# A change to a kernel

A Trainium2 kernel in Tile. Each change is traced through the code before it is run; then its result is given, and at the end why.

## The inputs

From the reference program:

~~~python
D_MODEL = 1024
BATCH = 1
SEQ = 512
DEPTH = 2
CHUNK = 64
N_META = 16
Q_BLOCK = 128
DIFF_HEADS = 4
DIFF_HEAD_DIM = 64
DIFF_V_DIM = 2 * DIFF_HEAD_DIM
FOX_HEADS = 8
FOX_HEAD_DIM = 64
DIFF_QK_W = DIFF_HEADS * 2 * DIFF_HEAD_DIM
DIFF_V_W = DIFF_HEADS * DIFF_V_DIM
FOX_W = FOX_HEADS * FOX_HEAD_DIM
EVEN_IN_W = 2 * DIFF_QK_W + DIFF_V_W + 3 * FOX_W + FOX_HEADS
EVEN_MIX_W = DIFF_V_W + FOX_W
RET_HEADS = 4
RET_QK_DIM = D_MODEL // RET_HEADS
RET_V_DIM = 2 * RET_QK_DIM
RET_QK_W = RET_HEADS * RET_QK_DIM
RET_V_W = RET_HEADS * RET_V_DIM
RET_IN_W = 2 * RET_QK_W + 2 * RET_V_W
D_FF = 4 * D_MODEL
N_EVEN = (DEPTH + 1) // 2
N_ODD = DEPTH // 2
DEEPNORM_ALPHA = (2 * DEPTH) ** 0.25
DEEPNORM_BETA = (8 * DEPTH) ** -0.25
LN_EPS = 1e-5
RMS_EPS = 1e-6
kernel_name = "hybrid_diff_fox_retention_deepnorm"
F32 = jnp.float32
_drawn_inputs = setup_inputs
def setup_inputs(seed: int = 0) -> dict:
    key = jax.random.key(seed)
    ks = jax.random.split(key, 13)
    def nrm(k, shape, scale):
        return jax.random.normal(k, shape, F32) * scale
    beta = DEEPNORM_BETA
    x = nrm(ks[0], (BATCH, SEQ, D_MODEL), 1.0)
    meta_tokens = nrm(ks[1], (N_META, D_MODEL), 1.0)
    even_col_scale = jnp.concatenate([
        jnp.ones((2 * DIFF_QK_W,), F32), jnp.full((DIFF_V_W,), beta, F32),
        jnp.ones((2 * FOX_W,), F32), jnp.full((FOX_W,), beta, F32),
        jnp.ones((FOX_HEADS,), F32)])
    even_w_in = nrm(ks[2], (N_EVEN, D_MODEL, EVEN_IN_W), D_MODEL ** -0.5) * even_col_scale
    even_f_bias = jnp.linspace(1.0, 6.0, FOX_HEADS, dtype=F32) + nrm(ks[3], (N_EVEN, FOX_HEADS), 0.1)
    diff_lambda = nrm(ks[4], (N_EVEN, 4, DIFF_HEAD_DIM), 0.1)
    diff_subln_g = 1.0 + nrm(ks[5], (N_EVEN, DIFF_V_DIM), 0.02)
    even_w_out = nrm(ks[6], (N_EVEN, EVEN_MIX_W, D_MODEL), EVEN_MIX_W ** -0.5 * beta)
    ret_col_scale = jnp.concatenate([
        jnp.ones((2 * RET_QK_W,), F32), jnp.full((RET_V_W,), beta, F32), jnp.ones((RET_V_W,), F32)])
    ret_w_in = nrm(ks[7], (N_ODD, D_MODEL, RET_IN_W), D_MODEL ** -0.5) * ret_col_scale
    ret_w_out = nrm(ks[8], (N_ODD, RET_V_W, D_MODEL), RET_V_W ** -0.5 * beta)
    ln_g = 1.0 + nrm(ks[9], (DEPTH, 2, D_MODEL), 0.02)
    ln_b = nrm(ks[10], (DEPTH, 2, D_MODEL), 0.02)
    ffn_w1 = nrm(ks[11], (DEPTH, D_MODEL, D_FF), D_MODEL ** -0.5 * beta)
    ffn_w2 = nrm(ks[12], (DEPTH, D_FF, D_MODEL), D_FF ** -0.5 * beta)
    return {"x": x, "meta_tokens": meta_tokens, "even_w_in": even_w_in, "even_f_bias": even_f_bias,
            "diff_lambda": diff_lambda, "diff_subln_g": diff_subln_g, "even_w_out": even_w_out,
            "ret_w_in": ret_w_in, "ret_w_out": ret_w_out, "ln_g": ln_g, "ln_b": ln_b,
            "ffn_w1": ffn_w1, "ffn_w2": ffn_w2}
def setup_inputs(seed=0):
    import zlib
    import numpy as np
    out = dict(_drawn_inputs(seed))
    spreads = {}
    factors = {'diff_lambda': 24.458, 'diff_subln_g': 8.0, 'even_f_bias': 3.433}
    for name, (base, spread) in spreads.items():
        noise = np.random.default_rng([zlib.crc32(name.encode()), seed]).standard_normal(out[name].shape)
        drawn = base * np.exp(spread * noise) if base else spread * noise
        out[name] = __import__('jax').numpy.asarray(drawn.astype(out[name].dtype))
    for name, factor in factors.items():
        out[name] = (out[name] * factor).astype(out[name].dtype)
    return out
~~~

## The kernel

This version passes the check below.

~~~python
import math
from contextlib import ExitStack
import concourse.bass as bass
import concourse.tile as tile
from concourse import mybir
from concourse._compat import with_exitstack
F32 = mybir.dt.float32
F32R = mybir.dt.float32r
AF = mybir.ActivationFunctionType
ALU = mybir.AluOpType
AX = mybir.AxisListType
P = 128
D = 1024
KT = D // P
SEQ = 512
META = 16
L = SEQ + META
HALF = L // 2
STACK = 6 * META
CHUNK = 64
DIFF_HEADS = 4
FOX_HEADS = 8
RET_HEADS = 4
DFF = 4096
NG = 4
ALPHA = math.sqrt(2.0)
LAM_INIT = 0.8 - 0.6 * math.exp(0.0)
LN_EPS = 1e-5
RMS_EPS = 1e-6
BIG = 1.0e30
SQ_SCALE = 2.0 ** -40
N_STAG = 6
N_PRE = 3
LAST_SPLIT = 256
AHEAD = 4
MEAN_AT, VAR_AT = 0, 2
GROUP = 2
RET_GROUP = 2
RET_VAR = 0
SQ_AT = 0
POWER_AT = 1
NORM_AT = 2
ON_ACT = 1
DLAG = 1
FLAG = 1
GATE = mybir.DependencyInfo(mybir.DependencyClass.NoSync, mybir.DependencyReason.SCHED_ONLY)
def weight_plan():
    plan = []
    qa, ka, va, qb, kb, vb = (512 * i for i in range(6))
    def wide(name, c0):
        for kk in range(4):
            plan.append(("B", name, 0, 256 * kk, c0))
    def tall(name, c0, r0=0):
        plan.append(("A", name, 0, r0, c0))
    wide("even_w_in", va)
    for p in range(8):
        q0, k0 = (qa + P * p, ka + P * p) if p < 4 else (qb + P * (p - 4), kb + P * (p - 4))
        if p == 4:
            wide("even_w_in", vb)
        tall("even_w_in", q0)
        tall("even_w_in", k0)
    for f in range(KT):
        tall("even_w_out", P * f)
    def mlp(layer):
        def up(g, f):
            plan.append(("A", "ffn_w1", layer, 0, D * g + P * f))
        def down(g, f):
            plan.append(("A", "ffn_w2", layer, D * g, P * f))
        for f in range(8):
            up(0, f)
        for g in range(NG):
            if g + 1 < NG:
                up(g + 1, 0)
                up(g + 1, 1)
            for f in range(KT):
                down(g, f)
            if g + 1 < NG:
                for f in range(2, 8):
                    up(g + 1, f)
    mlp(0)
    def ret_qk(h):
        for base in (0, 1024):
            for t in range(2):
                tall("ret_w_in", base + 256 * h + P * t)
    ret_qk(0)
    for h in range(RET_HEADS):
        wide("ret_w_in", 2048 + 512 * h)
        for t in range(4):
            tall("ret_w_in", 4096 + 512 * h + P * t)
        if h + 1 < RET_HEADS:
            ret_qk(h + 1)
        if h % 2:
            for c in range(4):
                for g in (h - 1, h):
                    plan.append(("C", "ret_w_out", 0, 512 * g, 256 * c))
    mlp(1)
    return plan
@with_exitstack
def kernel_body(
    ctx: ExitStack,
    tc: tile.TileContext,
    x: bass.AP,
    w: bass.AP,
    wfb: bass.AP,
    fbias: bass.AP,
    lamv: bass.AP,
    subln: bass.AP,
    lnp: bass.AP,
    c_nb: bass.AP,
    c_fm: bass.AP,
    c_rd: bass.AP,
    c_rm: bass.AP,
    c_id: bass.AP,
    c_mb: bass.AP,
    c_sel: bass.AP,
    c_e4: bass.AP,
    out: bass.AP,
):
    nc = tc.nc
    act, dve, pe = nc.scalar, nc.vector, nc.tensor
    plan = weight_plan()
    cpool = ctx.enter_context(tc.tile_pool(name="cpool", bufs=1))
    upool = ctx.enter_context(tc.tile_pool(name="upool", bufs=44))
    rpool = ctx.enter_context(tc.tile_pool(name="rpool", bufs=3))
    spool = ctx.enter_context(tc.tile_pool(name="spool", bufs=64))
    ps_mm = ctx.enter_context(tc.tile_pool(name="ps_mm", bufs=2, space=bass.MemoryType.PSUM))
    ps_s = ctx.enter_context(tc.tile_pool(name="ps_s", bufs=4, space=bass.MemoryType.PSUM))
    def both(dt=F32, name="u"):
        return upool.tile([P, 2, L], dt, tag="u", name=name)
    def two(dt=F32, name="u"):
        t = both(dt, name)
        return t[:, 0, :], t[:, 1, :]
    def flat(dt, name):
        return both(dt, name).rearrange("p a b -> p (a b)")[:, :1024]
    def bank(name="bank"):
        return ps_s.tile([P, 512], F32, tag="s", name=name)
    def two_banks(name="mm"):
        return ps_mm.tile([P, 2, 512], F32, tag="mm", name=name)
    def small(shape, name="sm"):
        return spool.tile(shape, F32, tag="sm", name=name)
    def f(t):
        return t.bitcast(F32)
    def dup(t, n):
        return t.rearrange("p (o n) -> p o n", o=1).broadcast_to([P, 2, n])
    def use_log_exp(after=None):
        if after is None:
            act.preload_act_table_set("natural_log_exp_and_others")
        else:
            with tc.issue_after(after.ins):
                act.preload_act_table_set("natural_log_exp_and_others")
    queue = {"next": 0, "used": 0, "ready": [], "open": None}
    marks = {}
    def prepare():
        i = queue["next"]
        if i == len(plan):
            return
        queue["next"] += 1
        raw = rpool.tile([P, 1024], F32, tag="raw", name="raw")
        load = nc.sync.dma_start(out=raw, in_=w[i])
        if i - AHEAD in marks:
            tc.add_manual_dep(load.ins, marks[i - AHEAD], GATE, reason="weights on time")
        wh, wl = flat(F32R, "wh"), flat(F32R, "wl")
        act.copy(out=wh, in_=raw)
        dve.tensor_tensor(out=wl, in0=raw, in1=f(wh), op=ALU.subtract)
        queue["ready"].append((wh, wl))
    def weights(kind, ahead=2):
        while queue["next"] < min(len(plan), queue["used"] + 1 + ahead):
            prepare()
        assert plan[queue["used"]][0] == kind
        queue["open"] = queue["used"]
        queue["used"] += 1
        wh, wl = queue["ready"].pop(0)
        k, n = {"A": (8, P), "B": (2, 512), "C": (4, 256)}[kind]
        return tuple(t.rearrange("p (k n) -> p k n", k=k, n=n) for t in (wh, wl))
    PASSES = ((0, 0), (0, 1), (1, 0))
    def product(outs, pairs, lo=0, hi=None):
        hi = len(pairs) if hi is None else hi
        for k in range(lo, hi):
            lhs, rhs = pairs[k]
            for i, (a, b) in enumerate(PASSES):
                for dst, sel in outs:
                    mm = pe.matmul(dst, lhsT=lhs[a], rhs=sel(rhs[b]), start=k == 0 and i == 0,
                                   stop=k == len(pairs) - 1 and i == 2)
                    if queue["open"] is not None:
                        marks[queue["open"]] = mm.ins.name
                        queue["open"] = None
    def cols(c0, n):
        return lambda t: t[:, c0:c0 + n]
    def stationary(wt, k):
        return [wt[0][:, k, :], wt[1][:, k, :]]
    def dense_parts(wt, xs, span):
        c0, n = span
        pairs = [[stationary(wt, k), xs[k]] for k in range(len(xs))]
        if n == L:
            ps = two_banks()
            outs = [(ps[:, 0, :HALF], cols(0, HALF)), (ps[:, 1, :HALF], cols(HALF, HALF))]
            return ps[:, :, :HALF], outs, pairs
        ps = bank()
        return ps[:, :n], [(ps[:, :n], cols(c0, n))], pairs
    def dense(wt, xs, span):
        ps, outs, pairs = dense_parts(wt, xs, span)
        product(outs, pairs)
        return ps
    def dense_steps(wt, xs, span, size, done):
        ps, outs, pairs = dense_parts(wt, xs, span)
        for lo in range(0, len(pairs), size):
            product(outs, pairs, lo, lo + size)
            if lo + size < len(pairs):
                yield
        done(ps)
    def run_all(steps):
        for _ in steps:
            pass
    def on(t, span):
        c0, n = span
        v = t[:, c0:c0 + n]
        if n == L:
            v = v.rearrange("p (a b) -> p a b", a=2)
        return v
    ident = cpool.tile([P, P], F32, name="ident")
    ones = cpool.tile([P, P], F32, name="ones")
    lnp_sb = cpool.tile([P, 4, 2, KT], F32, name="lnp_sb")
    sub_sb = cpool.tile([P, 1], F32, name="sub_sb")
    lam = cpool.tile([P, 1], F32, name="lam")
    fb_sb = cpool.tile([FOX_HEADS, 1], F32, name="fb_sb")
    mb_sb = cpool.tile([META, 16, META], F32, name="mb_sb")
    sm_d = cpool.tile([META, 8, META], F32, name="sm_d")
    sm_f = cpool.tile([META, 8, META], F32, name="sm_f")
    e4_sb = cpool.tile([P, 4, 4], F32, name="e4_sb")
    wfb_sb = cpool.tile([P, KT, FOX_HEADS], F32, name="wfb_sb")
    wfb_h = cpool.tile([P, KT, FOX_HEADS], F32R, name="wfb_h")
    hm = cpool.tile([P, KT, STACK], F32R, name="hm")
    km = cpool.tile([P, 2, 2, STACK], F32R, name="km")
    wfb_l = cpool.tile([P, KT, FOX_HEADS], F32R, name="wfb_l")
    FULL = (0, L)
    use_log_exp()
    def split(src, dst=None, rows=slice(0, P), n=L):
        src = src[:, :n]
        h, l = dst or two(F32R, "s")
        act.copy(out=h[rows, :n], in_=src)
        dve.tensor_tensor(out=l[rows, :n], in0=src, in1=f(h)[rows, :n], op=ALU.subtract)
        return h, l
    def split_span(ps, span, scale=1.0, dst=None):
        h, l = dst or two(F32R, "s")
        act.activation(out=on(h, span), in_=ps, func=AF.Copy, scale=scale)
        if scale == 1.0:
            dve.tensor_tensor(out=on(l, span), in0=ps, in1=on(f(h), span), op=ALU.subtract)
        else:
            dve.scalar_tensor_tensor(out=on(l, span), in0=ps, scalar=scale, in1=on(f(h), span),
                                     op0=ALU.mult, op1=ALU.subtract)
        return h, l
    xs = []
    for j in range(KT // 2):
        raw = both(F32, "xf")
        for i in range(2):
            nc.sync.dma_start(out=raw[:, i, :], in_=x[2 * j + i])
        for i in range(2):
            xs.append(split(raw[:, i, :]))
        prepare()
    lv_sb, b4_sb = two(F32, "lv_b4")
    lv_sb = lv_sb[:, :256].rearrange("p (a b) -> p a b", a=4)
    b4_sb = b4_sb[:, :512].rearrange("p (a b) -> p a b", a=4)
    sel = two(F32, "sel") + two(F32, "sel")[:1]
    nb = two(F32, "nb") + two(F32, "nb")
    fm = two(F32, "fm")[0]
    dve.memset(ones, 1.0)
    def load_constants():
        for h in range(DIFF_HEADS):
            nc.sync.dma_start(out=nb[h], in_=c_nb[h])
        nc.sync.dma_start(out=mb_sb, in_=c_mb)
        nc.sync.dma_start(out=lv_sb, in_=lamv)
        nc.sync.dma_start(out=ident, in_=c_id)
        nc.sync.dma_start(out=wfb_sb, in_=wfb)
        nc.sync.dma_start(out=fb_sb, in_=fbias)
        for j in range(3):
            nc.sync.dma_start(out=sel[j][0:FOX_HEADS, :512], in_=c_sel[j])
        nc.sync.dma_start(out=fm, in_=c_fm)
        nc.sync.dma_start(out=e4_sb, in_=c_e4[:, :16].rearrange("p (a b) -> p a b", a=4))
        nc.sync.dma_start(out=b4_sb[0:4], in_=c_e4[0:4, 16:].rearrange("p (a b) -> p a b", a=4))
        nc.sync.dma_start(out=sub_sb, in_=subln)
        nc.sync.dma_start(out=lnp_sb, in_=lnp)
    def split_stack(src, low, n):
        t = two(F32R, "st")[0]
        act.copy(out=t[:STACK, :n], in_=src)
        rows = slice(32 * low, 32 * low + 32)
        dve.tensor_tensor(out=t[rows, :n], in0=src[rows, :], in1=f(t)[rows, :n], op=ALU.subtract)
        return t
    BLOCKS = [(META + P * t, P) for t in range(4)] + [(0, META)]
    def value_block(xs, wts, t, dst=None):
        c0, n = BLOCKS[t]
        ps = bank("v_ps")
        for k in range(KT):
            for i, (a, b) in enumerate(PASSES):
                pe.matmul(ps[:n, :], lhsT=xs[k][b][:, c0:c0 + n], rhs=wts[k // 2][a][:, k % 2, :],
                          start=k == 0 and i == 0, stop=k == KT - 1 and i == 2)
        return split(ps[:n, :], dst=dst, rows=slice(0, n), n=512)
    def meta_value_block(wts):
        ps = bank("v_ps")
        for k in range(KT):
            for a in range(2):
                pe.matmul(ps[:STACK, :], lhsT=hm[:, k, :], rhs=wts[k // 2][a][:, k % 2, :], start=k == 0 and a == 0,
                          stop=k == KT - 1 and a == 1)
        return split_stack(ps[:STACK, :], 2, 512)
    def value_streamed(xs):
        accs = [bank("v_ps") for _ in range(4)] + [two_banks("vm_ps")[:, 0, :]]
        for k in range(KT):
            if k % 2 == 0:
                wt = weights("B", ahead=3)
            for t, (c0, n) in enumerate(BLOCKS):
                for i, (a, b) in enumerate(PASSES):
                    pe.matmul(accs[t][:n, :], lhsT=xs[k][b][:, c0:c0 + n], rhs=wt[a][:, k % 2, :],
                              start=k == 0 and i == 0, stop=k == KT - 1 and i == 2)
        return [split(accs[t][:n, :], rows=slice(0, n), n=512) for t, (c0, n) in enumerate(BLOCKS)]
    va = value_streamed(xs)
    load_constants()
    def q_steps(size, into):
        return dense_steps(weights("A"), xs, FULL, size,
                           lambda ps: into.append(split_span(ps, FULL, scale=-0.125)))
    def k_steps(size, into):
        return dense_steps(weights("A"), xs, FULL, size, lambda ps: into.append(split_span(ps, FULL)))
    def lam_terms():
        prod = two(F32, "prod")[0][:, :64]
        dots = [small([P, 1], "dot") for _ in range(2)]
        for i in range(2):
            dve.tensor_tensor_reduce(out=prod, in0=lv_sb[:, 2 * i, :], in1=lv_sb[:, 2 * i + 1, :], scale=1.0,
                                     scalar=0.0, op0=ALU.mult, op1=ALU.add, accum_out=dots[i])
            act.activation(out=dots[i], in_=dots[i], func=AF.Exp)
        dve.scalar_tensor_tensor(out=lam, in0=dots[0], scalar=LAM_INIT, in1=dots[1], op0=ALU.add, op1=ALU.subtract)
    R8 = slice(0, FOX_HEADS)
    def forget_sums():
        act.copy(out=wfb_h, in_=wfb_sb)
        dve.tensor_tensor(out=wfb_l, in0=wfb_sb, in1=f(wfb_h), op=ALU.subtract)
        ps = two_banks("fb_ps")
        product([(ps[R8, 0, :HALF], cols(0, HALF)), (ps[R8, 1, :HALF], cols(HALF, HALF))],
                [((wfb_h[:, k, :], wfb_l[:, k, :]), xs[k]) for k in range(KT)])
        z, e, t, r = (v[R8] for v in two(F32, "fz") + two(F32, "ft"))
        dve.tensor_scalar(out=z.rearrange("p (a b) -> p a b", a=2), in0=ps[R8, :, :HALF], scalar1=fb_sb,
                          scalar2=None, op0=ALU.add)
        dve.scalar_tensor_tensor(out=e, in0=z, scalar=-1.0, in1=z, op0=ALU.mult, op1=ALU.max)
        act.activation(out=e, in_=e, func=AF.Exp, scale=-1.0)
        dve.tensor_scalar(out=t, in0=e, scalar1=1.0, scalar2=None, op0=ALU.add)
        dve.tensor_scalar(out=r, in0=t, scalar1=-1.0, scalar2=None, op0=ALU.add)
        dve.tensor_tensor(out=e, in0=e, in1=r, op=ALU.subtract)
        act.activation(out=t, in_=t, func=AF.Ln)
        act.activation(out=r, in_=t, func=AF.Exp, scale=-1.0)
        dve.tensor_tensor(out=e, in0=e, in1=r, op=ALU.mult)
        dve.tensor_tensor(out=t, in0=t, in1=e, op=ALU.add)
        dve.scalar_tensor_tensor(out=z, in0=z, scalar=0.0, in1=t, op0=ALU.min, op1=ALU.subtract)
        dve.memset(r, 1.0)
        cum = two(F32, "cum")[0][R8]
        dve.tensor_tensor_scan(out=cum, data0=r, data1=z, initial=0.0, op0=ALU.mult, op1=ALU.add)
        one = two(F32R, "one")[0]
        act.copy(out=one[R8], in_=r)
        return [t[R8] for t in split(cum, rows=R8)] + [one[R8]]
    def forget_rows(srcs):
        selr = two(F32R, "selr") + two(F32R, "selr")[:1]
        for j in range(3):
            act.copy(out=selr[j][R8, :512], in_=sel[j][R8, :512])
        table = []
        for g in range(2):
            sides = two(F32R, "rows")
            for side in range(2):
                ps = two_banks("rows_ps")
                m = 2 * g + side
                for b in range(2):
                    for j in range(3):
                        pe.matmul(ps[:, b, :HALF], lhsT=selr[j][R8, P * m:P * m + P],
                                  rhs=srcs[j][:, b * HALF:b * HALF + HALF], start=j == 0, stop=j == 2)
                act.copy(out=on(sides[side], FULL), in_=ps[:, :, :HALF])
            table.append(sides)
        return table
    def score_tile(q, k, rows, i, bias, fox, e):
        keys, c0 = META + P * (i + 1), META + P * i
        segs = [(0, keys)] if keys <= 512 else [(0, HALF), (HALF, HALF)]
        init = 3.0e38
        for k0, n in segs:
            ps = bank("s_ps")
            ops = [(q[a][rows, c0:c0 + P], k[b][rows, k0:k0 + n]) for a, b in PASSES]
            if fox is not None:
                (fq, fk), base = fox
                ops.append((fq[base:base + 32, c0:c0 + P], fk[base:base + 32, k0:k0 + n]))
            for j, (lhs, rhs) in enumerate(ops):
                pe.matmul(ps[:, :n], lhsT=lhs, rhs=rhs, start=j == 0, stop=j == len(ops) - 1)
            off = P * (3 - i) + k0
            low = small([P, 1], "low")
            dve.tensor_tensor_reduce(out=e[:, k0:k0 + n], in0=ps[:, :n], in1=bias[:, off:off + n], scale=1.0,
                                     scalar=init, op0=ALU.add, op1=ALU.min, accum_out=low)
            init = low
        s = small([P, 1], "sum")
        act.activation(out=e, in_=e, func=AF.Exp, bias=init, scale=-1.0, accum_out=s)
        return s
    def key_tiles(tiles):
        return [tiles[0][:, :META + P], tiles[0][:, META + P:2 * META + 3 * P], tiles[1][:, :META + 3 * P], tiles[2]]
    def meta_scores(q, k, rows, fox, slot, into):
        ps = bank("sm_ps")
        ops = [(q[a][rows, :META], k[b][rows, :META]) for a, b in PASSES]
        if fox is not None:
            (fq, fk), base = fox
            ops.append((fq[base:base + 32, :META], fk[base:base + 32, :META]))
        for j, (lhs, rhs) in enumerate(ops):
            pe.matmul(ps[:META, :META], lhsT=lhs, rhs=rhs, start=j == 0, stop=j == len(ops) - 1)
        dve.tensor_tensor(out=into[:, slot % 8, :], in0=ps[:META, :META], in1=mb_sb[:, slot, :], op=ALU.add)
    def turn(ps_list):
        banks = [[(0, i) for i in range(4)], [(1, 1), (1, 2), (1, 3), (3, 3)], [(2, 2), (2, 3)]]
        turned = []
        for blocks in banks:
            ps = bank("t_ps")
            for c, (j, i) in enumerate(blocks):
                pe.transpose(out=ps[:, P * c:P * c + P], in_=ps_list[i][:, META + P * j:META + P * j + P],
                             identity=ident)
            n = P * len(blocks)
            turned.append(split(ps[:, :n], n=n))
        ps = bank("t_ps")
        for i in range(4):
            pe.transpose(out=ps[:META, P * i:P * i + P], in_=ps_list[i][:, :META], identity=ident)
        turned.append(split(ps[:META, :512], rows=slice(0, META), n=512))
        return turned
    def mix_values(turned, v, vc0, ps):
        spans = [(0, 0, P, 0, 512, 0), (1, 1, P, 0, 384, 128), (2, 2, P, 0, 256, 256), (1, 3, P, 384, 128, 384),
                 (3, 4, META, 0, 512, 0)]
        stacked = not isinstance(v[4], tuple)
        if stacked:
            spans = spans[:4]
        for s, (src, blk, rows, s0, n, o0) in enumerate(spans):
            for i, (a, b) in enumerate(PASSES):
                pe.matmul(ps[:, o0:o0 + n], lhsT=v[blk][a][:rows, vc0:vc0 + P], rhs=turned[src][b][:rows, s0:s0 + n],
                          start=s == 0 and i == 0, stop=s == 4 and i == 2)
        if stacked:
            pe.matmul(ps, lhsT=v[4][:STACK, vc0:vc0 + P], rhs=turned[3][:STACK, :512], start=False, stop=True)
    os_ = [None] * KT
    od_t = [both(F32, "od") for _ in range(2)]
    od = [od_t[h // 2][:, h % 2, :] for h in range(4)]
    def diff_scores(h, q, k, filler):
        pools = [two(F32, "e") for _ in range(3)]
        maps = [key_tiles([t[m] for t in pools]) for m in range(2)]
        sums = {}
        def finish(i):
            e0, e1 = maps[0][i], maps[1][i]
            r0, r1 = small([P, 1], "r"), small([P, 1], "r")
            dve.reciprocal(out=r1, in_=sums[i, 1])
            if ON_ACT:
                dve.tensor_tensor(out=r1, in0=r1, in1=lam, op=ALU.mult)
                act.activation(out=e1, in_=e1, func=AF.Copy, scale=r1)
            else:
                dve.tensor_scalar(out=e1, in0=e1, scalar1=r1, scalar2=lam, op0=ALU.mult, op1=ALU.mult)
            dve.reciprocal(out=r0, in_=sums[i, 0])
            dve.scalar_tensor_tensor(out=e0, in0=e0, scalar=r0, in1=e1, op0=ALU.mult, op1=ALU.subtract)
        for i in range(4):
            for m in (1, 0):
                sums[i, m] = score_tile(q, k, slice(64 * m, 64 * m + 64), i, nb[h], None, maps[m][i])
                if m == DLAG and i:
                    finish(i - 1)
            next(filler, None)
        finish(3)
        for m in range(2):
            meta_scores(q, k, slice(64 * m, 64 * m + 64), None, 2 * h + m, sm_d)
        return maps[0]
    def diff_mix(h, turned):
        ps = bank("o_ps")
        mix_values(turned, va, P * h, ps)
        act.copy(out=od[h][:, META:], in_=ps)
    def meta_softmax(s, n):
        mn, sm, rs = (small([META, 8], nm)[:, :n] for nm in ("mmn", "msm", "mrs"))
        wide = lambda t: t.rearrange("p (a o) -> p a o", o=1).broadcast_to([META, n, META])
        dve.tensor_reduce(out=mn, in_=s, axis=AX.X, op=ALU.min)
        dve.tensor_tensor(out=s, in0=s, in1=wide(mn), op=ALU.subtract)
        act.activation(out=s, in_=s, func=AF.Exp, scale=-1.0)
        dve.tensor_reduce(out=sm, in_=s, axis=AX.X, op=ALU.add)
        dve.reciprocal(out=rs, in_=sm)
        dve.tensor_tensor(out=s, in0=s, in1=wide(rs), op=ALU.mult)
    def meta_turn(p, n):
        ps = bank("mt_ps")
        for i in range(n):
            pe.transpose(out=ps[:META, META * i:META * i + META], in_=p[:, i, :], identity=ident[:META, :META])
        return split(ps[:META, :META * n], rows=slice(0, META), n=META * n)
    def diff_meta_probs():
        meta_softmax(sm_d, 8)
        pairs = sm_d.rearrange("p (h m) k -> p h m k", m=2)
        dve.tensor_scalar(out=pairs[:, :, 1, :], in0=pairs[:, :, 1, :], scalar1=lam[:META], scalar2=None, op0=ALU.mult)
        pm = two(F32, "pm")[0][:META, :64].rearrange("p (a b) -> p a b", a=4)
        dve.tensor_tensor(out=pm, in0=pairs[:, :, 0, :], in1=pairs[:, :, 1, :], op=ALU.subtract)
        return pm
    def diff_meta_mix(pm):
        pt = meta_turn(pm, 4)
        ps = bank("mo_ps")
        for h in range(4):
            for i, (a, b) in enumerate(PASSES):
                pe.matmul(ps[:, META * h:META * h + META], lhsT=va[4][a][:META, P * h:P * h + P],
                          rhs=pt[b][:META, META * h:META * h + META], start=i == 0, stop=i == 2)
        for j in range(2):
            act.copy(out=od_t[j][:, :, :META],
                     in_=ps[:, 2 * META * j:2 * META * j + 2 * META].rearrange("p (a b) -> p a b", a=2))
    R4 = slice(0, 4)
    def diff_squares():
        sqs = [both(F32, "sq") for _ in range(2)]
        for sq, od in zip(sqs, od_t):
            dve.tensor_scalar(out=sq, in0=od, scalar1=2.0 ** 100, scalar2=-2.0 ** 100, op0=ALU.min, op1=ALU.max)
            act.activation(out=sq, in_=sq, func=AF.Square, scale=SQ_SCALE)
        return sqs
    def diff_power(sqs):
        ms = two_banks("ms_ps")
        for j, sq in enumerate(sqs):
            for i in range(2):
                h = 2 * j + i
                for b in range(2):
                    pe.matmul(ms[R4, b, :HALF], lhsT=e4_sb[:, h, :], rhs=sq[:, i, b * HALF:b * HALF + HALF],
                              start=h == 0, stop=h == 3)
        m, k, r, u = (v[R4] for v in two(F32, "m4") + two(F32, "r4"))
        dve.tensor_scalar(out=m.rearrange("p (a b) -> p a b", a=2), in0=ms[R4, :, :HALF], scalar1=2.0 ** 60,
                          scalar2=RMS_EPS * SQ_SCALE * SQ_SCALE, op0=ALU.min, op1=ALU.add)
        dve.tensor_scalar(out=k, in0=m, scalar1=2.0 ** 41, scalar2=None, op0=ALU.is_lt)
        use_log_exp(act.activation(out=u, in_=m, func=AF.Sqrt))
        dve.reciprocal(out=r, in_=u)
        newton(r, m, u)
        dve.tensor_tensor(out=r, in0=r, in1=k, op=ALU.mult)
        dve.tensor_scalar(out=sub_sb, in0=sub_sb, scalar1=(1.0 - LAM_INIT) * SQ_SCALE, scalar2=None, op0=ALU.mult)
        return r
    def diff_norm(r):
        for h in range(4):
            bc = two_banks("bc_ps")
            for b in range(2):
                pe.matmul(bc[:, b, :HALF], lhsT=b4_sb[R4, h, :], rhs=r[:, b * HALF:b * HALF + HALF],
                          start=True, stop=True)
            dve.scalar_tensor_tensor(out=on(od[h], FULL), in0=on(od[h], FULL), scalar=sub_sb, in1=bc[:, :, :HALF],
                                     op0=ALU.mult, op1=ALU.mult)
            os_[h] = split(od[h])
    def newton(r, v, u):
        dve.tensor_tensor(out=u, in0=r, in1=r, op=ALU.mult)
        dve.tensor_tensor(out=u, in0=u, in1=v, op=ALU.mult)
        dve.tensor_scalar(out=u, in0=u, scalar1=-0.5, scalar2=1.5, op0=ALU.mult, op1=ALU.add)
        dve.tensor_tensor(out=r, in0=r, in1=u, op=ALU.mult)
    def fox_scores(h, q, k, filler):
        rows = slice(64 * (h % 2), 64 * (h % 2) + 64)
        fox = (fox_rows[h // 4], 32 * (h % 4))
        es = key_tiles(two(F32, "e") + two(F32, "e")[:1])
        def finish(i, s):
            r = small([P, 1], "r")
            dve.reciprocal(out=r, in_=s)
            dve.tensor_scalar(out=es[i], in0=es[i], scalar1=r, scalar2=None, op0=ALU.mult)
        for i in range(4):
            s = score_tile(q, k, rows, i, fm, fox, es[i])
            if FLAG:
                if i:
                    finish(i - 1, last)
                last = s
            else:
                finish(i, s)
            next(filler, None)
        if FLAG:
            finish(3, last)
        meta_scores(q, k, rows, fox, 8 + h, sm_f)
        return es
    def fox_mix(h, turned):
        rows = slice(64 * (h % 2), 64 * (h % 2) + 64)
        if h % 2 == 0:
            os_[4 + h // 2] = two(F32R, "o")
        dh, dl = os_[4 + h // 2]
        ps = bank("o_ps")
        mix_values(turned, vb, P * (h // 2), ps)
        act.copy(out=dh[rows, META:], in_=ps[rows, :])
        dve.tensor_tensor(out=dl[rows, META:], in0=ps[rows, :], in1=f(dh)[rows, META:], op=ALU.subtract)
    def fox_meta(h0, h1):
        n = h1 - h0
        p = sm_f[:, h0:h1, :]
        meta_softmax(p, n)
        pt = meta_turn(p, n)
        ps = bank("mo_ps")
        for h in range(h0, h1):
            c = META * (h - h0)
            for i, (a, b) in enumerate(PASSES):
                pe.matmul(ps[:, c:c + META], lhsT=vb[4][a][:META, P * (h // 2):P * (h // 2) + P],
                          rhs=pt[b][:META, c:c + META], start=i == 0, stop=i == 2)
        for h in range(h0, h1):
            rows = slice(64 * (h % 2), 64 * (h % 2) + 64)
            dh, dl = os_[4 + h // 2]
            src = ps[rows, META * (h - h0):META * (h - h0) + META]
            act.copy(out=dh[rows, :META], in_=src)
            dve.tensor_tensor(out=dl[rows, :META], in0=src, in1=f(dh)[rows, :META], op=ALU.subtract)
    sums = forget_sums()
    got = []
    run_all(q_steps(8, got))
    run_all(k_steps(8, got))
    lam_terms()
    def chain(*steps):
        for part in steps:
            yield from part()
    def qk_filler(size, into):
        return chain(lambda: q_steps(size, into), lambda: (yield_once()), lambda: k_steps(size, into))
    def yield_once():
        yield
    def value_filler(bw, into):
        for t in range(4):
            into.append(value_block(xs, bw, t))
            yield
    waiting = None
    bw, vb = None, []
    for h in range(4):
        q, k = got
        got = []
        if h < 3:
            filler = qk_filler(4, got)
            if h == 0:
                next(filler)
        else:
            bw = [weights("B") for _ in range(4)]
            filler = value_filler(bw, vb)
        es = diff_scores(h, q, k, filler)
        run_all(filler)
        if waiting is not None:
            diff_mix(h - 1, waiting)
        if h == 1:
            fox_rows = forget_rows(sums)
        waiting = turn(es)
    pm = diff_meta_probs()
    vb.append(value_block(xs, bw, 4))
    bw = None
    diff_mix(3, waiting)
    waiting = None
    run_all(q_steps(8, got))
    diff_meta_mix(pm)
    run_all(k_steps(8, got))
    y_t = []
    early = []
    for h in range(8):
        if h % 2 == 0:
            q, k = got
            got = []
        if h < 6:
            filler = (q_steps if h % 2 == 0 else k_steps)(2, got)
        else:
            if h == 6:
                for j in range(KT // 2):
                    t = both(F32, "y")
                    for i in range(2):
                        nc.sync.dma_start(out=t[:, i, :], in_=x[2 * j + i])
                    y_t.append(t)
            parts = dense_parts(weights("A"), os_[:6] + [None] * 2, FULL)
            early.append(parts)
            def some(parts):
                for lo in (0, 2, 4):
                    product(parts[1], parts[2], lo, lo + 2)
                    yield
            filler = some(parts)
        es = fox_scores(h, q, k, filler)
        run_all(filler)
        if waiting is not None:
            fox_mix(h - 1, waiting)
        if h == 4:
            fox_meta(0, 4)
        if h == SQ_AT:
            sqs = diff_squares()
        if h == POWER_AT:
            r4 = diff_power(sqs)
            sqs = None
        if h == NORM_AT:
            diff_norm(r4)
        waiting = turn(es)
    q = k = got = nb = fm = fox_rows = xs = None
    fox_mix(7, waiting)
    waiting = None
    fox_meta(4, 8)
    va = vb = None
    y = [y_t[k // 2][:, k % 2, :] for k in range(KT)]
    def rsqrt_of(ps, n, scale, eps_col):
        (r, v), (u, _) = ((a[:, :n], b[:, :n]) for a, b in (two(F32, "rs"), two(F32, "ru")))
        dve.tensor_scalar(out=v, in0=ps[:, :n], scalar1=scale, scalar2=(LN_EPS, RMS_EPS)[eps_col],
                          op0=ALU.mult, op1=ALU.add)
        act.activation(out=r, in_=v, func=AF.Ln)
        act.activation(out=r, in_=r, func=AF.Exp, scale=-0.5)
        newton(r, v, u)
        return r
    def sum_rows(acc, n):
        ps = bank("sum_ps")
        pe.matmul(ps[:, :n], lhsT=ones, rhs=acc[:, :n], start=True, stop=True)
        return ps
    def tile_sum(tiles, n):
        acc = tiles[0]
        for t in tiles[1:]:
            dve.tensor_tensor(out=acc, in0=acc, in1=t, op=ALU.add)
        dve.tensor_tensor(out=acc[:, 0, :], in0=acc[:, 0, :], in1=acc[:, 1, :], op=ALU.add)
        return acc[:, 0, :]
    def layer_norm(span, li, hs, final=False):
        c0, n = span
        ys = [t[:, :, c0:c0 + n] for t in y_t]
        acc = both(F32, "acc")[:, :, :n]
        dve.tensor_tensor(out=acc, in0=ys[0], in1=ys[1], op=ALU.add)
        yield
        dve.tensor_tensor(out=acc, in0=acc, in1=ys[2], op=ALU.add)
        yield
        dve.tensor_tensor(out=acc, in0=acc, in1=ys[3], op=ALU.add)
        acc = tile_sum([acc], n)
        yield
        mu = dup(sum_rows(acc, n)[:, :n], n)
        sqs = []
        total = bank("sum_ps") if final else None
        for j, t in enumerate(ys):
            dve.scalar_tensor_tensor(out=t, in0=mu, scalar=-1.0 / D, in1=t, op0=ALU.mult, op1=ALU.add)
            sq = both(F32, "sq")[:, :, :n]
            act.activation(out=sq, in_=t, func=AF.Square)
            sqs.append(sq)
            if final:
                for i in range(2):
                    pe.matmul(total[:, :n], lhsT=ones, rhs=sq[:, i, :], start=j == 0 and i == 0, stop=j == 3 and i == 1)
        if not final:
            acc = tile_sum(sqs, n)
            yield
            total = sum_rows(acc, n)
        else:
            yield
        r = dup(rsqrt_of(total, n, 1.0 / D, 0), n)
        for j, t in enumerate(ys):
            dve.tensor_tensor(out=t, in0=t, in1=r, op=ALU.mult)
            for i in range(2):
                k = 2 * j + i
                g, b = lnp_sb[:, li, 0, k:k + 1], lnp_sb[:, li, 1, k:k + 1]
                if hs is not None:
                    act.activation(out=hs[j][0][:, i, c0:c0 + n], in_=t[:, i, :], func=AF.Identity, bias=b, scale=g)
                if final and i:
                    dve.tensor_scalar(out=t[:, i, :], in0=t[:, i, :], scalar1=g, scalar2=b, op0=ALU.mult, op1=ALU.add)
                else:
                    act.activation(out=t[:, i, :], in_=t[:, i, :], func=AF.Identity, bias=b, scale=g)
                if hs is None:
                    nc.sync.dma_start(out=out[k][:, c0 - META:c0 - META + n], in_=t[:, i, :])
            if hs is not None:
                hh, hl = (v[:, :, c0:c0 + n] for v in hs[j])
                dve.tensor_tensor(out=hl, in0=t, in1=f(hh), op=ALU.subtract)
                if li == 1 and c0 == 0:
                    for i, v in enumerate((hh, hl)):
                        dst = hm[:, 2 * j:2 * j + 2, :].rearrange("p k (c a n) -> p k c a n", c=3, a=2)
                        act.copy(out=dst[:, :, :, i, :], in_=f(v)[:, :, :META].rearrange(
                            "p k (o n) -> p k o n", o=1).broadcast_to([P, 2, 3, META]))
    def new_hidden():
        tiles = [(both(F32R, "hh"), both(F32R, "hl")) for _ in range(KT // 2)]
        return tiles, [(tiles[k // 2][0][:, k % 2, :], tiles[k // 2][1][:, k % 2, :]) for k in range(KT)]
    def step(norm, times=1):
        for _ in range(times):
            next(norm, None)
    def interleave(runs, norm):
        for i, run in enumerate(runs):
            run(i)
            if i in (0, 3):
                step(norm)
        step(norm)
    def tail(jobs, full, a, b, norm):
        skip = KT - len(jobs)
        n = KT - N_STAG
        for get, run in jobs[:n - skip]:
            run(get(), full)
        held = [(get(), run) for get, run in jobs[n - skip:]]
        first, second = norm(a), norm(b)
        for i, (wt, run) in enumerate(held):
            run(wt, a)
            if i < N_PRE:
                prepare()
            if i + n in (3, 5, 7):
                step(first)
        def later(i):
            held[i][1](held[i][0], b)
            if i + N_PRE < len(held):
                prepare()
            if i + n in (3, 5, 7):
                step(second)
        interleave([later] * len(held), first)
        return second
    def together(held, xs, span, norm=None):
        parts = [dense_parts(wt, xs, span) for wt, _ in held]
        for j in range(KT // 2):
            for _, outs, pairs in parts:
                product(outs, pairs, 2 * j, 2 * j + 2)
            if norm is not None and j == MEAN_AT:
                step(norm)
        for (_, put), (ps, _, _) in zip(held, parts):
            put(ps, span)
    def begin(jobs, xs, a, b, norm):
        held = [(get(), put) for get, put in jobs]
        together(held[:GROUP], xs, a, norm)
        for i in range(GROUP, len(held)):
            together(held[i:i + 1], xs, a)
            if i == VAR_AT:
                step(norm)
        step(norm)
        together(held[:GROUP], xs, b)
        for i in range(len(held)):
            if i >= GROUP:
                together(held[i:i + 1], xs, b)
            prepare()
    def add_into(y, scale):
        def put(ps, span):
            if scale is None:
                dve.tensor_tensor(out=on(y, span), in0=on(y, span), in1=ps, op=ALU.add)
            else:
                dve.scalar_tensor_tensor(out=on(y, span), in0=on(y, span), scalar=scale, in1=ps,
                                         op0=ALU.mult, op1=ALU.add)
        return put
    def job(xs, put, kind="A"):
        return (lambda: weights(kind), lambda wt, span: put(dense(wt, xs, span), span))
    H1, H2 = (0, HALF), (HALF, HALF)
    E1, E2 = (META, LAST_SPLIT), (META + LAST_SPLIT, SEQ - LAST_SPLIT)
    S_FULL, S1, S2 = (META, SEQ), (META, SEQ // 2), (META + SEQ // 2, SEQ // 2)
    def squared(dst):
        def put(ps, span):
            r, s = two(F32, "relu")
            n = span[1]
            a = r[:, :n].rearrange("p (a b) -> p a b", a=2) if n == L else r[:, :n]
            act.activation(out=a, in_=ps, func=AF.Relu)
            gh, gl = (t[:, span[0]:span[0] + n] for t in dst)
            act.activation(out=gh, in_=r[:, :n], func=AF.Square)
            dve.tensor_tensor(out=s[:, :n], in0=r[:, :n], in1=r[:, :n], op=ALU.mult)
            dve.tensor_tensor(out=gl, in0=s[:, :n], in1=f(gh), op=ALU.subtract)
        return put
    def mlp(hs, full, a, b, norm, gs):
        for g in range(NG):
            nxt = []
            def up(into, upto):
                while len(into) < upto:
                    dst = two(F32R, "g")
                    get, run = job(hs, squared(dst))
                    run(get(), full)
                    into.append(dst)
            up(gs, 8)
            if g + 1 < NG:
                up(nxt, 2)
            jobs = [job(gs, add_into(y[k], ALPHA if g == 0 else None)) for k in range(KT)]
            if g + 1 < NG:
                for get, run in jobs:
                    run(get(), full)
                up(nxt, 8)
            else:
                return tail(jobs, full, a, b, norm)
            gs = nxt
    def mlp_start(hs, a, b, norm):
        gs = [two(F32R, "g") for _ in range(N_STAG)]
        begin([(lambda: weights("A"), squared(d)) for d in gs], hs, a, b, norm)
        return gs
    ht, hs = new_hidden()
    for k, (ps, outs, pairs) in enumerate(early):
        for i in (6, 7):
            pairs[i][1] = os_[i]
        product(outs, pairs, 6, 8)
        add_into(y[k], ALPHA)(ps, FULL)
    early = ps = outs = pairs = None
    norm = tail([job(os_, add_into(y[k], ALPHA)) for k in range(2, KT)], FULL, H1, H2,
                lambda span, t=ht: layer_norm(span, 0, t))
    os_ = None
    gs = mlp_start(hs, H1, H2, norm)
    ht, h2 = new_hidden()
    norm = mlp(hs, FULL, H1, H2, lambda span, t=ht: layer_norm(span, 1, t), gs)
    gs = None
    hs = h2
    def ret_consts(h):
        d, m = two(F32, "rd")
        nc.sync.dma_start(out=d[:, :512], in_=c_rd[h])
        nc.sync.dma_start(out=m[:STACK, :512], in_=c_rm[h])
        return d, m
    def ret_qk():
        dst = [two(F32R, "qk") for _ in range(4)]
        for t in range(4):
            span = S_FULL if t < 2 else FULL
            split_span(dense(weights("A"), hs, span), span, dst=dst[t])
        return dst[:2], dst[2:]
    def ret_start(norm):
        dst = [two(F32R, "qk") for _ in range(4)]
        aw = [weights("A") for _ in range(4)]
        bw = [weights("B") for _ in range(4)]
        v = [None] * 5
        held = [(aw[t], lambda ps, span, t=t: split_span(ps, span, dst=dst[t])) for t in range(4)]
        q1 = (META, HALF - META)
        together(held[:2], hs, q1, norm)
        together(held[2:], hs, H1)
        if RET_VAR == 0:
            step(norm)
        v[0] = value_block(hs, bw, 0)
        if RET_VAR == 1:
            step(norm)
        v[4] = meta_value_block(bw)
        step(norm)
        together(held[:RET_GROUP], hs, H2)
        together(held[RET_GROUP:], hs, H2)
        return dst[:2], dst[2:], v, bw
    def ret_scores(q, k, d, m):
        banks = [[(META, P, 0, 512)], [(META + P, P, P, 384), (META + 3 * P, P, 3 * P, P)],
                 [(META + 2 * P, P, 2 * P, 256)], [(0, STACK, 0, 512)]]
        turned = []
        for t in range(2):
            for a in range(2):
                act.copy(out=km[:, t, a, :].rearrange("p (c n) -> p c n", n=META), in_=f(k[t][a])[:, :META].rearrange(
                    "p (o n) -> p o n", o=1).broadcast_to([P, STACK // META, META]))
        for bi, blocks in enumerate(banks):
            s = two(F32, "s")[0]
            used = 0
            for k0, rows, q0, n in blocks:
                ps = bank("s_ps")
                i = 0
                for t in range(2):
                    for a, b in PASSES:
                        pe.matmul(ps[:rows, :n], lhsT=k[t][a][:, k0:k0 + rows] if bi < 3 else km[:, t, a, :],
                                  rhs=q[t][b][:, META + q0:META + q0 + n], start=i == 0, stop=i == 5)
                        i += 1
                src = m if bi == 3 else d
                dve.tensor_tensor(out=s[:rows, used:used + n], in0=ps[:rows, :n], in1=src[:rows, :n], op=ALU.mult)
                used += n
            turned.append(split(s, n=used) if bi < 3 else split_stack(s[:STACK, :used], 1, used))
        return turned
    def ret_values(turned, v):
        os_, sqs = [], []
        for j in range(2):
            o, sq = both(F32, "o")[:, :, :512], both(F32, "sq")[:, :, :512]
            for i in range(2):
                ps = bank("o_ps")
                mix_values(turned, v, P * (2 * j + i), ps)
                act.copy(out=o[:, i, :], in_=ps)
            act.activation(out=sq, in_=o, func=AF.Square)
            os_.append(o)
            sqs.append(sq)
        return os_, sqs
    def ret_gate(os_, sqs):
        acc = tile_sum(sqs, 512)
        gates = [both(F32, "gate")[:, :, :512] for _ in range(2)]
        for e in range(4):
            ps = dense(weights("A"), hs, S_FULL)
            silu = act.activation(out=gates[e // 2][:, e % 2, :], in_=ps, func=AF.Silu)
            if e == 0:
                use_log_exp(silu)
                r = dup(rsqrt_of(sum_rows(acc, 512), 512, 1.0 / 512, 1), 512)
                for o in os_:
                    dve.tensor_tensor(out=o, in0=o, in1=r, op=ALU.mult)
        use_log_exp(silu)
        ys = []
        for g, o in zip(gates, os_):
            dve.tensor_tensor(out=g, in0=g, in1=o, op=ALU.mult)
            yh, yl = both(F32R, "yh")[:, :, :512], both(F32R, "yl")[:, :, :512]
            act.copy(out=yh, in_=g)
            dve.tensor_tensor(out=yl, in0=g, in1=f(yh), op=ALU.subtract)
            ys += [(yh[:, i, :], yl[:, i, :]) for i in range(2)]
        return ys
    def out_jobs(ys, scale):
        held = []
        def out_job(c):
            t, j = c // 2, c % 2
            def get():
                if len(held) == t:
                    held.append([weights("C") for _ in range(2)])
                return held[t]
            def run(wts, span):
                c0, n = span
                ps = bank()
                pairs = [(stationary([p[:, :, P * j:P * j + P] for p in wts[i // 4]], i % 4), ys[i]) for i in range(8)]
                product([(ps[:, :n], cols(c0 - META, n))], pairs)
                add_into(y[c], scale)(ps[:, :n], span)
            return get, run
        return [out_job(c) for c in range(KT)]
    consts = ret_consts(0)
    q, k, v, bw = ret_start(norm)
    ys = []
    for h in range(RET_HEADS):
        if h:
            bw = [weights("B") for _ in range(4)]
            v = [None] * 5
        for t in range(5):
            if t == (0 if h == 2 else 2 if h == 0 else 1):
                turned = ret_scores(q, k, *consts)
            if v[t] is None:
                v[t] = value_block(hs, bw, t) if t < 4 else meta_value_block(bw)
        bw = None
        outs = ret_values(turned, v)
        turned = v = None
        ys += ret_gate(*outs)
        outs = None
        if h + 1 < RET_HEADS:
            consts = ret_consts(h + 1)
            q, k = ret_qk()
        if h % 2:
            jobs = out_jobs(ys, ALPHA if h == 1 else None)
            ys = []
            if h == 1:
                for get, run in jobs:
                    run(get(), S_FULL)
            else:
                ht, h2 = new_hidden()
                norm = tail(jobs, S_FULL, S1, S2, lambda span, t=ht: layer_norm(span, 2, t))
    jobs = None
    hs = h2
    ys = None
    gs = mlp_start(hs, S1, S2, norm)
    norm = mlp(hs, S_FULL, E1, E2, lambda span: layer_norm(span, 3, None, span is E2), gs)
    step(norm, 3)
def kernel(**inputs):
    import numpy as np
    import concourse.bacc as bacc
    from concourse.bass_utils import run_bass_kernel_spmd
    given = {k: np.asarray(v) for k, v in inputs.items()}
    f32 = np.float32
    x = np.concatenate([given["meta_tokens"], given["x"][0]], axis=0)
    tiles = []
    for kind, name, layer, r0, c0 in weight_plan():
        kt, n = {"A": (8, 128), "B": (2, 512), "C": (4, 256)}[kind]
        block = given[name][layer][r0:r0 + 128 * kt, c0:c0 + n]
        tiles.append(block.reshape(kt, 128, n).transpose(1, 0, 2).reshape(128, 1024))
    p = np.arange(P)[:, None]
    col = np.arange(L)[None, :]
    q_pos = META + 384 + p
    dist = np.abs(q_pos - col).astype(np.float64)
    hidden = (col + CHUNK - META) // CHUNK > (q_pos + CHUNK - META) // CHUNK
    slopes = 2.0 ** (-8.0 * np.arange(1, DIFF_HEADS + 1) / DIFF_HEADS)
    c_nb = np.stack([np.where(hidden, BIG, s * dist) for s in slopes])
    c_fm = np.where(col > q_pos, BIG, 0.0)
    log_gamma = np.log1p(-(2.0 ** (-5.0 - np.arange(RET_HEADS))))
    i = np.arange(512)[None, :]
    c_rd = np.stack([np.where(p // CHUNK > i // CHUNK, 0.0, np.exp(lg * np.abs(i - p)) / 16.0) for lg in log_gamma])
    m = np.arange(META)[:, None]
    c_rm = np.stack([np.tile(np.exp(lg * (i + META - m)) / 16.0, (STACK // META, 1)) for lg in log_gamma])
    mi, mj = np.arange(META)[:, None], np.arange(META)[None, :]
    c_mb = np.zeros((META, 16, META))
    for h in range(DIFF_HEADS):
        c_mb[:, 2 * h] = c_mb[:, 2 * h + 1] = slopes[h] * np.abs(mi - mj)
    c_mb[:, 8:] = np.where(mj > mi, BIG, 0.0)[:, None, :]
    c_sel = np.zeros((3, FOX_HEADS, 4, P))
    for h in range(FOX_HEADS):
        g, base = h // 4, 32 * (h % 4)
        c_sel[0, h, 2 * g, base] = -1.0
        c_sel[1, h, 2 * g, base + 1] = -1.0
        c_sel[2, 0, 2 * g, base + 2:base + 4] = 1.0
        c_sel[2, 0, 2 * g + 1, base:base + 2] = 1.0
        c_sel[0, h, 2 * g + 1, base + 2] = 1.0
        c_sel[1, h, 2 * g + 1, base + 3] = 1.0
    c_e4 = np.zeros((P, 16 + 4 * P))
    for h in range(4):
        c_e4[:, 5 * h] = 1.0 / P
        c_e4[h, 16 + P * h:16 + P * h + P] = 1.0
    layout = {
        "x": np.ascontiguousarray(x.T).reshape(KT, P, L),
        "w": np.stack(tiles),
        "wfb": given["even_w_in"][0][:, 3072:].reshape(KT, P, FOX_HEADS).transpose(1, 0, 2),
        "fbias": given["even_f_bias"][0].reshape(FOX_HEADS, 1),
        "lamv": np.broadcast_to(given["diff_lambda"][0], (P, 4, 64)),
        "subln": given["diff_subln_g"][0].reshape(P, 1),
        "lnp": np.stack([given["ln_g"].reshape(4, KT, P), given["ln_b"].reshape(4, KT, P)], axis=1).transpose(3, 0, 1, 2),
        "c_nb": c_nb.astype(f32),
        "c_fm": c_fm.astype(f32),
        "c_rd": c_rd.astype(f32),
        "c_rm": c_rm.astype(f32),
        "c_id": np.eye(P, dtype=f32),
        "c_mb": c_mb.astype(f32),
        "c_sel": c_sel.reshape(3, FOX_HEADS, 512).astype(f32),
        "c_e4": c_e4.astype(f32),
    }
    nc = bacc.Bacc("TRN2", target_bir_lowering=False, num_devices=1)
    arrays, args = {}, []
    for name, a in layout.items():
        a = np.ascontiguousarray(a)
        arrays[f"in_{name}"] = a
        args.append(nc.dram_tensor(f"in_{name}", a.shape, mybir.dt.from_np(a.dtype), kind="ExternalInput").ap())
    args.append(nc.dram_tensor("out", (KT, P, SEQ), F32, kind="ExternalOutput").ap())
    with tile.TileContext(nc, schedule_with_timeline_sim=True) as tc:
        kernel_body(tc, *args)
    r = run_bass_kernel_spmd(nc, [arrays], core_ids=[0])
    got = r.results[0]["out"].reshape(D, SEQ)
    return np.ascontiguousarray(got.T).reshape(1, SEQ, D)
~~~

## The check

Each version is built for the chip and then run in the instruction-level simulator with its race detector on. The run must end, and the outputs must be finite and agree with the reference within bounds. A version can fail by a data race, a semaphore race, a deadlock, NaN or inf, wrong values, a read of memory that it has not written, or a refusal by the build. The simulator fills memory that was never written with NaN and refuses most reads of bytes that still belong to an earlier tile. Tile gives a tile its slot at its first write; tiles of one tag take their slots in the order in which the code first writes them, while other ready work may be reordered; a deadlock over slots is found when the kernel is built.

## Change 1, to the kernel above

~~~diff
--- before.py
+++ after.py
@@ -37,6 +37,7 @@
 GROUP = 2
 RET_GROUP = 2
 RET_VAR = 0
+WIDE = 6
 SQ_AT = 0
 POWER_AT = 1
 NORM_AT = 2
@@ -400,16 +401,25 @@
         for j, (lhs, rhs) in enumerate(ops):
             pe.matmul(ps[:META, :META], lhsT=lhs, rhs=rhs, start=j == 0, stop=j == len(ops) - 1)
         dve.tensor_tensor(out=into[:, slot % 8, :], in0=ps[:META, :META], in1=mb_sb[:, slot, :], op=ALU.add)
-    def turn(ps_list):
+    def turn(ps_list, wide=True):
         banks = [[(0, i) for i in range(4)], [(1, 1), (1, 2), (1, 3), (3, 3)], [(2, 2), (2, 3)]]
-        turned = []
-        for blocks in banks:
-            ps = bank("t_ps")
+        def flip(ps, blocks):
             for c, (j, i) in enumerate(blocks):
                 pe.transpose(out=ps[:, P * c:P * c + P], in_=ps_list[i][:, META + P * j:META + P * j + P],
                              identity=ident)
-            n = P * len(blocks)
-            turned.append(split(ps[:, :n], n=n))
+        turned = []
+        if wide:
+            ps = two_banks("t_ps")
+            h, l = (both(F32R, "turned")[:, :, :512] for _ in range(2))
+            for b in range(2):
+                flip(ps[:, b, :], banks[b])
+            act.copy(out=h, in_=ps)
+            dve.tensor_tensor(out=l, in0=ps, in1=f(h), op=ALU.subtract)
+            turned = [(h[:, b, :], l[:, b, :]) for b in range(2)]
+        for blocks in banks[len(turned):]:
+            ps = bank("t_ps")
+            flip(ps, blocks)
+            turned.append(split(ps, n=P * len(blocks)))
         ps = bank("t_ps")
         for i in range(4):
             pe.transpose(out=ps[:META, P * i:P * i + P], in_=ps_list[i][:, :META], identity=ident)
@@ -654,7 +664,7 @@
             sqs = None
         if h == NORM_AT:
             diff_norm(r4)
-        waiting = turn(es)
+        waiting = turn(es, h < WIDE)
     q = k = got = nb = fm = fox_rows = xs = None
     fox_mix(7, waiting)
     waiting = None
~~~

### Trace

1. The diff, hunk by hunk.
 - Constant `WIDE = 6` is added.
 - `turn` gains `wide=True`. Its transposes move into `flip`. With `wide`, blocks 0 and 1 go to one `two_banks("t_ps")` (pool `ps_mm`, tag "mm", 2 slots of 2 banks). They are evacuated to two `both(F32R, "turned")` tiles (tag "u", 44 slots) sliced to [P, 2, 512]. The rest use `bank` (tag "s") and `split`.
 - The fox loop calls `turn(es, h < WIDE)`. The diff loop keeps `turn(es)`, so it is wide for h = 0..3.

2. Shapes in `flip`. `banks[0]` is (0,0),(0,1),(0,2),(0,3) and `banks[1]` is (1,1),(1,2),(1,3),(3,3). Each has four blocks of 128, so `ps[:, b, :]` is filled over columns 0..511 for b = 0 and 1. Does `act.copy(out=h, in_=ps)` read anything unwritten? It reads 2 x 512 columns, all written by the eight transposes. Each transpose stays inside one 2 KiB bank.

3. Transpose sources. `ps_list[i][:, META + P*j : META + P*j + P]` needs tile i to have at least META + P(j+1) columns. The key tiles hold 144, 272, 400 and 528 columns, and every block has j <= i. For (3,3) the range is 400..528 in a 528-wide tile. In bounds, as the same blocks were before.

4. Operand legality. The ScalarE copy reads a PSUM operand spanning two banks, and writes float32r to SBUF. The Trainium skill, in its advanced engine details, says one instruction may read several PSUM banks. The older `on(sides[side], FULL)` copy also reads `ps[:, :, :HALF]` across both banks. In the subtract, `in0=ps` is the single PSUM input and `f(h)` is SBUF, so the limit of one PSUM tensor input on VectorE holds. The shapes are [P,2,512] for output and both inputs. `f(h)` bitcasts a sliced 3-D view, a form that `f(yh)` in `ret_gate` has too. Both matmul operands remain float32r: `h` comes from ScalarE and `l` from VectorE with float32r output.

5. Is the return layout still what `mix_values` indexes? It takes `turned[src][b][:rows, s0:s0+n]` with src 0, 1, 2, 3. Wide gives `turned = [(h[:,0,:], l[:,0,:]), (h[:,1,:], l[:,1,:])]`; then `banks[2:]` appends entry 2 and the meta block appends entry 3. Span (1, 3, P, 384, 128, 384) reads columns 384..511 of entry 1, which is block (3,3), the fourth in `banks[1]`. Span (0, ..., 512) reads all of entry 0. Index b = 0 is the high part and b = 1 the low part, matching `PASSES`. Entry 2 spans 256 columns and is read for 256.

6. Narrow path, h = 6 and 7. `turned = []`, so `banks[0:]` runs three times with `split(ps, n=P*len(blocks))`. `split` starts with `src = src[:, :n]`, so passing the whole tile gives 512, 512 and 256 columns. That matches the old `ps[:, :n]`; the unwritten half of the third bank is never read.

7. Names. `flip(ps, blocks)` takes its bank as a parameter, so rebinding `ps` afterwards does not matter. `h` and `l` are locals of `turn`; the outer head index is evaluated as `h < WIDE` in the caller's scope. `WIDE` is module-level.

8. Does the added "mm" tile starve that tag of its two slots? Diff loop, h = 0: the generator has opened one "mm" tile for q through `next(filler)`, but `run_all(filler)` comes before `turn`, so both q and k products have reached `done(ps)`. At h = 1, `forget_rows` takes four "mm" tiles in sequence, each emptied by `act.copy` before `turn`. At h = 3 the filler uses "s" banks. No accumulation is open in "mm" at any diff turn.

9. Fox loop, h = 0..5: the filler is `q_steps` or `k_steps` with size 2. That is four products, and `run_all` ends it before `turn`. At h = 1 `ms_ps` is read in `diff_power`; at h = 2 the four `bc_ps` tiles are read in `diff_norm`; both happen earlier than the turn. So the wide tile finds its slots freed by readers that precede it.

10. The dangerous place is `early`. At h = 6 `dense_parts` opens one "mm" tile whose products stop at pair 6; at h = 7 a second is opened. Both stay live until the loop over `early` after `fox_meta(4, 8)`. A wide turn at h = 7 would need a third slot that is freed only later, a certain cycle. The call passes `h < WIDE`: 6 < 6 is false and 7 < 6 is false. The turn at h = 5 is wide, and its `act.copy` and subtract need only work already traced, so it frees its slot before `early[1]` needs one. `fox_mix(7)` and `fox_meta` use only `bank`.

11. "u" slots. Before, four `split` calls made four `two` tiles. Now wide takes `h` and `l` (two tiles) plus one for block 2 and one for meta, again four. The es tiles are alive until the meta transposes in both versions, and `waiting` is consumed at the same `diff_mix` or `fox_mix`. In code order the live count at each first write is the same, and every new dependency points backwards. The first writes go `h` by ScalarE, then `l` by VectorE, consistent with creation order.

12. PSUM space: "mm" is 2 x 2 banks and "s" is 4 x 1, in all 8. "s" demand per wide turn falls from four to two, so that side only loosens.

13. Bank sharing and order. Could ScalarE and VectorE read the pair of banks together? The subtract reads `f(h)`, which the copy writes, so it starts after the copy completes. Could PE write bank 1 while ScalarE reads bank 0? The copy covers both banks, hence waits on all eight transposes. A next "mm" user's first write into the same slot waits on the tile's release, which comes after the subtract. The PSUM page says a `first_mm` clears bits only in its own bank and quadrants. The transposes here accumulate nothing, and no open group shares either bank, so no partial sum is lost.

14. Weighing: no step left a fault. The arithmetic per element is unchanged: same transposes, same rounding, same subtraction. The riskiest new access is the wide PSUM tile competing with the held `early` accumulators, closed by `waiting = turn(es, h < WIDE)` with `WIDE = 6`. The forecast is that the check passes.

Verdict before the run: it passes the check (chance of passing: 94 in 100).

### Result

The version passed the check.

## Why change 1 passed

A near version deadlocked:

~~~text
DeadlockException: Deadlock detected!
Tile raw_3367 (needed by I-3368, InstDMACopy from kernel.py::160) is waiting for a slot of tag 'raw' (without tag= or offset=, a tile's tag is its name) of pool 'rpool' (bufs=3); all of that tag's slots are held by raw_3349, raw_3355, raw_3361.
Tile t_ps_3232 (needed by I-3235, InstMatmult from kernel.py::408) is waiting for a slot of tag 'mm' of pool 'ps_mm' (bufs=2); all of that tag's slots are held by mm_2962, mm_3113.
If the tiles on a line above must be live at the same time, raise bufs= for their tag or give some of them another tag.
  line 1064, in kernel: with tile.TileContext(nc, schedule_with_timeline_sim=True) as tc:
~~~

From that version to this one:

~~~diff
--- before.py
+++ after.py
@@ -621,5 +621,5 @@
         if h == 1:
             fox_rows = forget_rows(sums)
-        waiting = turn(es, h < WIDE)
+        waiting = turn(es)
     pm = diff_meta_probs()
     vb.append(value_block(xs, bw, 4))
@@ -665,5 +665,5 @@
         if h == NORM_AT:
             diff_norm(r4)
-        waiting = turn(es)
+        waiting = turn(es, h < WIDE)
     q = k = got = nb = fm = fox_rows = xs = None
     fox_mix(7, waiting)
~~~

The easiest place to break is the fox loop at heads 6 and 7. There `parts = dense_parts(weights("A"), os_[:6] + [None] * 2, FULL)` opens an "mm" tile, and `some` stops at pair 6. Both `early` tiles therefore stay live until the later loop with `product(outs, pairs, 6, 8)` and its `add_into`. `ps_mm` has two slots, so from head 7 none is free. The wide path of `turn` takes its `t_ps` from the same tag. `waiting = turn(es, h < WIDE)` with `WIDE = 6` sends heads 6 and 7 to `bank`, tag "s".

The near version had plain `turn(es)` in the fox loop, so every head was wide. At head 6 one slot was still free; at head 7 `t_ps_3232` waits while `mm_2962` and `mm_3113` hold both slots. Only `dense_parts` leaves the name "mm" on such a tile, and the only two of its tiles open at a turn are the `early` pair, at head 7. Those are released only after pairs 6 and 7, which need `os_[7]`. `fox_mix(7, waiting)` writes `os_[7]` from that very turn, which closes the cycle. The `raw_3367` line is likely a consequence: weight preparation stalls behind the blocked work. The diff-loop difference is inert, since h is 0 to 3 and always below 6. The rule, that a tile waits when its tag's slots are all held, is in the message; the lifetimes are in the code.

The trace in hindsight. The forecast was right. Step 10 decided it: it counted the two held `early` tiles, named the third slot that a wide turn at head 7 would need, and closed it with `h < WIDE`. The near run confirms that cycle. Recounted: four "u" tiles per turn before and after, "s" tiles per wide turn down from four to two, key tiles of 144, 272, 400 and 528 columns, eight transposes filling both banks. The pass settles, for the build and simulator, the slot order in steps 8, 9 and 11 and the two-bank operands in step 4. The chip was not run; there the several-bank read rests on the Trainium skill's advanced engine details.

To carry over. When a change moves a PSUM tile to a tag with few slots, list the accumulators of that tag held open across loop trips, and check each trip, the last ones above all, for a free slot. If the held tiles' closing work depends on the new tile, a missing slot is a deadlock.
